# A change to a kernel

A Trainium2 kernel in Tile for eight cores. Each change is traced through the code before it is run; then its result is given, and at the end why.

## The inputs

From the reference program:

~~~python
D_MODEL = 1024
BATCH = 1
SEQ = 1024
DEPTH = 1
BRANCH_WIDTH = D_MODEL // 2
HEAD_DIM = 64
N_BRANCH = 4
CONV_WIDTH_A = BRANCH_WIDTH
CONV_K = 3
NSA_HEADS = BRANCH_WIDTH // HEAD_DIM
NSA_KV_GROUPS = 2
NSA_REP = NSA_HEADS // NSA_KV_GROUPS
NSA_WIDTH = NSA_HEADS * HEAD_DIM
KV_WIDTH = NSA_KV_GROUPS * HEAD_DIM
CMP_BLOCK = 32
CMP_STRIDE = 16
SLC_BLOCK = 64
SLC_TOPN = 16
WIN = 512
Q_BLOCK = 128
NEG = -1e30
FORCE = 1e6
POOL_WINDOWS = (2, 4, 8, 16)
POOL_GROUPS = len(POOL_WINDOWS)
POOL_GROUP_DIM = BRANCH_WIDTH // POOL_GROUPS
POOL_WIDTH = BRANCH_WIDTH
SGU_CHUNK = 128
SGU_GROUPS = 4
SGU_WIDTH = BRANCH_WIDTH
SGU_GROUP_DIM = SGU_WIDTH // SGU_GROUPS
D_FF = 2816
FF_CONV_K = 3
RMS_EPS = 1e-6
IN_SPLITS = (CONV_WIDTH_A, CONV_WIDTH_A, CONV_WIDTH_A, NSA_WIDTH, 6 * KV_WIDTH, 3 * NSA_HEADS,
             POOL_WIDTH, 2 * SGU_WIDTH, N_BRANCH * D_MODEL)
N_IN = sum(IN_SPLITS)
kernel_name = 'hybrid_gated_parallel_mixer'
_drawn_inputs = setup_float32
def setup_float32(seed: int = 0) -> dict:
    key = jax.random.key(0)
    k = jax.random.split(key, 20)
    f32 = jnp.float32
    nrm = lambda kk, shape: jax.random.normal(kk, shape, f32)
    L = DEPTH
    return {
        'x': nrm(k[0], (BATCH, SEQ, D_MODEL)),
        'norm1_g': 1.0 + 0.1 * nrm(k[1], (L, D_MODEL)),
        'w_in': nrm(k[2], (L, D_MODEL, N_IN)) * D_MODEL ** -0.5,
        'conv_a_w': nrm(k[3], (L, CONV_K, CONV_WIDTH_A)) * CONV_K ** -0.5,
        'qk_norm_g': 1.0 + 0.1 * nrm(k[4], (L, 4, HEAD_DIM)),
        'cmp_pe': 0.5 * nrm(k[5], (L, 2, CMP_BLOCK, HEAD_DIM)),
        'cmp_w1': nrm(k[6], (L, 2, CMP_BLOCK * HEAD_DIM, HEAD_DIM)) * (CMP_BLOCK * HEAD_DIM) ** -0.5,
        'cmp_w2': nrm(k[7], (L, 2, HEAD_DIM, HEAD_DIM)) * HEAD_DIM ** -0.5,
        'pool_w': nrm(k[8], (L, POOL_GROUPS, POOL_GROUP_DIM, POOL_GROUP_DIM)) * POOL_GROUP_DIM ** -0.5,
        'pool_scale': 1.0 + 0.1 * nrm(k[9], (L, POOL_WIDTH)),
        'sgu_norm_g': 1.0 + 0.1 * nrm(k[10], (L, SGU_WIDTH)),
        'sgu_w': nrm(k[11], (L, SGU_GROUPS, SGU_CHUNK, SGU_CHUNK)) * SGU_CHUNK ** -0.5,
        'sgu_b': 1.0 + 0.1 * nrm(k[12], (L, SGU_GROUPS, SGU_CHUNK)),
        'w_branch': nrm(k[13], (L, N_BRANCH, BRANCH_WIDTH, D_MODEL)) * BRANCH_WIDTH ** -0.5,
        'w_o': nrm(k[14], (L, D_MODEL, D_MODEL)) * D_MODEL ** -0.5,
        'norm2_g': 1.0 + 0.1 * nrm(k[15], (L, D_MODEL)),
        'w_up': nrm(k[16], (L, D_MODEL, 2 * D_FF)) * D_MODEL ** -0.5,
        'conv_ff_w': nrm(k[17], (L, FF_CONV_K, D_FF)) * FF_CONV_K ** -0.5,
        'w_down': nrm(k[18], (L, D_FF, D_MODEL)) * D_FF ** -0.5,
    }
def setup_float32(seed=0):
    import zlib
    import numpy as np
    out = dict(_drawn_inputs(seed))
    spreads = {}
    factors = {'qk_norm_g': 8.0, 'sgu_norm_g': 2.76}
    for name, (base, spread) in spreads.items():
        noise = np.random.default_rng([zlib.crc32(name.encode()), seed]).standard_normal(out[name].shape)
        drawn = base * np.exp(spread * noise) if base else spread * noise
        out[name] = __import__('jax').numpy.asarray(drawn.astype(out[name].dtype))
    for name, factor in factors.items():
        out[name] = (out[name] * factor).astype(out[name].dtype)
    return out
def setup_inputs():
    return {k: jnp.asarray(v).astype(jnp.bfloat16) for k, v in setup_float32(0).items()}
~~~

## The kernel

This version passes the check below. Parts that the changes do not touch are left out, as marked.

~~~python
import ml_dtypes
import numpy as np
from contextlib import ExitStack
from concourse import bass, mybir
F32 = mybir.dt.float32
BF = mybir.dt.bfloat16
ACT = mybir.ActivationFunctionType
OP = mybir.AluOpType
AX = mybir.AxisListType
GROUPS = [list(range(8))]
NEG = -1e30
def input_shard_spec():
    c = ("core_a", "core_b", "hbm")
    return {"conv_ff_w": (None, None, c), "conv_a_w": (None, None, c)}
def _consts():
    p = np.arange(128)[:, None]
    f = np.arange(128)[None, :]
    ident = (p == f).astype(np.float32)
    mu = np.where(f > p, NEG, 0.0)
    mut = np.where(p > f, NEG, 0.0)
    me = np.where(f <= p, NEG, 0.0)
    met = np.where(p <= f, NEG, 0.0)
# ... lines 23 to 40 left out
def kernel(tc, ins, outs):
    nc = tc.nc
    out = outs[0]
    V, S, PE, PL = nc.vector, nc.scalar, nc.tensor, nc.gpsimd
# ... lines 45 to 47 left out
    d_main = nc.inline_tensor(bf(main_np), name="c_main")
# ... lines 49 to 51 left out
    pid = nc.sync.partition_id()
    x2d = ins["x"][0]
    w_in = ins["w_in"][0]
# ... lines 55 to 58 left out
    def dma(o, i, eng=None, chain=0, after=None):
        ins_ = (eng or nc.sync).dma_start(out=o, in_=i)
        if after is not None:
            tc.add_manual_dep(ins_.ins, after.ins.name, dep, reason="behind the exchange")
        if chain:
            if len(wq) >= chain:
                tc.add_manual_dep(ins_.ins, wq[-chain].ins.name, dep, reason="throttle")
            wq.append(ins_)
        return ins_
    CH = 3
    with ExitStack() as es:
        cst = es.enter_context(tc.sbuf_pool(name="cst", bufs=1))
        wp = es.enter_context(tc.sbuf_pool(name="wp", bufs=14))
        p1 = ExitStack()
        wk = p1.enter_context(tc.sbuf_pool(name="wk", bufs=1))
# ... lines 74 to 76 left out
        def mmt(nm="mm"):
            return pp.tile([128, 512], F32, name=nm, tag="mm", bufs=6)
        def tpt(nm="tp"):
            return pp.tile([128, 1024], BF, name=nm, tag="tp", bufs=1)
        xt = cst.tile([128, 1024], BF, name="xt")
        ident = cst.tile([128, 128], BF, name="ident")
        prg = cst.tile([8, 128], BF, name="prg")
        g1t = cst.tile([128, 8], F32, name="g1t")
        dma(prg[:], ins["norm1_g"][0].rearrange("(k p) -> k p", p=128), eng=nc.scalar)
        dma(ident[:], d_ident[:, :], eng=nc.scalar)
        dma(xt[:], x2d[bass.ds(pid * 128, 128), :])
        prow = cst.tile([64, 128], BF, name="prow")
        prf = cst.tile([128, 64], F32, name="prf")
        V.memset(prow[:], 0.0)
        mhalf = cst.tile([128, 8], F32, name="mhalf")
        PL.memset(mhalf[:], -0.5)
        def whalf(nm):
            return wp.tile([128, 2048], BF, name=nm, tag="W")
        def wcols(nm, c0, n):
            r = []
            for u in range(2):
                v_ = whalf("%s_%d" % (nm, u))[:, 0:4 * n].rearrange("p (k n) -> p k n", k=4)
                dma(v_, w_in[512 * u:512 * u + 512, bass.ds(c0, n) if not isinstance(c0, int) else slice(c0, c0 + n)].rearrange("(k p) n -> p k n", p=128), chain=CH)
                r += [v_[:, k, :] for k in range(4)]
            return r
        w_kva = wcols("w_kva", 2048, 512)
        w_kvb = wcols("w_kvb", 2560, 280)
        w_q = wcols("w_q", 1536, 512)
        for r0, src in ((8, ins["norm2_g"][0].rearrange("(k p) -> k p", p=128)),
                        (16, ins["sgu_norm_g"][0].rearrange("(k p) -> k p", p=128)),
                        (20, ins["pool_scale"][0].rearrange("(k p) -> k p", p=128))):
            dma(prow[r0:r0 + src.shape[0], :], src)
        dma(prow[32:36, 0:64], ins["qk_norm_g"][0])
        for u in range(2):
            dma(prow[36:39, 64 * u:64 * u + 64], ins["conv_a_w"][0])
        aux = cst.tile([128, 28], F32, name="aux")
        dma(aux[:], d_aux[bass.ds(pid * 128, 128), :])
        anyv = aux[:, 0:8]
        R1 = cst.tile([128, 8, 262], BF, name="R1")
        R2 = cst.tile([128, 8, 384], BF, name="R2")
        H = cst.tile([128, 8, 8, 128], BF, name="H")
        TG = cst.tile([128, 8, 4, 128], BF, name="TG")
        ACr = cst.tile([128, 8, 128], BF, name="ACr")
        OB = cst.tile([128, 8, 64], BF, name="OB")
        KC = cst.tile([67, 128], BF, name="KC")
        RX = R1[0:2, :, 0:128]
        ARs = [R2[:, :, 128 * a:128 * a + 128] for a in range(3)]
        cc1 = es.enter_context(tc.collective(
            replica_groups=GROUPS, shared_outs=[R1[:], R2[:], H[:], TG[:], ACr[:], OB[:]], sems=15))
        dma(R2[64:67, :, :], d_krows[:, :].rearrange("a (r f) -> a r f", r=8))
        dma(KC[64:67, :], d_kc[:, :])
        def xchg(cc, i, dst, src, acq, **kw):
            inc = cc.remote_dma_broadcast_einops(dst, src, remote_sem=cc.sems[i], **kw)
            cc.wait_inc(cc.sems[i], inc, acquire=acq)
        A2A = dict(rearrange="R p S f -> S p R f")
        AG = dict(repeat="R p f -> S p R f")
        w1bd = wk.tile([128, 32, 128], BF, name="w1bd", tag="Pm0")
        V.memset(w1bd[0:64, :, 64:128], 0.0)
        PL.memset(w1bd[64:128, :, 0:64], 0.0)
        wac = cst.tile([128, 8, 5, 64], BF, name="wac")
        for i, c0 in enumerate((512, 1024, 0, 2840)):
            dma(wac[:, :, i, :], w_in[:, bass.ds(pid * 64 + c0, 64)].rearrange("(k p) n -> p k n", p=128))
        PL.tensor_copy(wac[:, :, 4, :], wac[:, :, 2, :])
        cmain = cst.tile([128, 5 * 128 + 512 + 1024], BF, name="cmain")
        dma(cmain[:, 0:640], d_main[:, 0:640])
        MU, MUT, ME, MET, TRIL = [cmain[:, i * 128:(i + 1) * 128] for i in range(5)]
        MC = cmain[:, 640:1152].rearrange("p (i n) -> p i n", i=8)
        MCT = cmain[:, 1152:2176]
        pe_n = cst.tile([32, 2, 64], BF, name="pe_n")
        dma(pe_n[:], ins["cmp_pe"][0].rearrange("j l d -> l j d"))
        w2t = cst.tile([128, 128], BF, name="w2t")
        V.memset(w2t[:], 0.0)
        for j in range(2):
            dma(w2t[64 * j:64 * j + 64, 64 * j:64 * j + 64], ins["cmp_w2"][0, j])
        order = [0, 2, 3, 1]
        tp = tpt()
        PE.transpose(tp[:, 0:8], prg[:], ident[0:8, 0:8])
        V.tensor_copy(g1t[:], tp[:, 0:8])
        g1 = g1t[:].unsqueeze(2)
        xT = cst.tile([128, 8, 128], BF, name="xT")
        tp = pp.tile([128, 1024], BF, name="tpx", tag="o", bufs=1)
        for k in range(8):
            PE.transpose(tp[:, k * 128:(k + 1) * 128], xt[:, k * 128:(k + 1) * 128], ident[:])
        for u in range(2):
            V.tensor_tensor(out=xT[:, 4 * u:4 * u + 4, :], in0=tp[:, 512 * u:512 * u + 512].rearrange("p (k s) -> p k s", k=4),
                            in1=g1[:, 4 * u:4 * u + 4].to_broadcast([128, 4, 128]), op=OP.mult)
        st = cst.tile([128, 2], F32, name="st")
        rst = cst.tile([128, 2], F32, name="rst")
        junk = wk.tile([128, 1024], BF, name="junk", tag="t2")
        S.activation(junk[:], xt[:], ACT.Square, accum_out=st[:, 0:1])
        V.tensor_scalar(out=st[:, 1:2], in0=st[:, 0:1], scalar1=1.0 / 1024, scalar2=1e-6, op0=OP.mult, op1=OP.add)
        PL.tensor_tensor(out=rst[:, 0:1], in0=st[:, 1:2], in1=mhalf[:, 0:1], op=OP.pow)
        r0 = rst[:, 0:1]
        epsq = cst.tile([128, 1], F32, name="epsq")
        V.tensor_scalar(out=epsq[:], in0=st[:, 1:2], scalar1=1e-6, scalar2=None, op0=OP.mult)
        V.tensor_scalar(out=rst[:, 1:2], in0=r0, scalar1=-1.0, scalar2=None, op0=OP.mult)
        hn = wk.tile([128, 1024], BF, name="hn", tag="t1")
        V.tensor_scalar(out=hn[:], in0=xt[:], scalar1=r0, scalar2=None, op0=OP.mult)
# ... lines 175 to 177 left out
        hT = cst.tile([128, 8, 128], BF, name="hT")
# ... lines 179 to 181 left out
        cvn = wk.tile([128, 2, 2, 64], BF, name="cvn")
# ... lines 183 to 189 left out
        B1 = wk.tile([128, 8, 262], BF, name="B1", tag="B1")
        B2 = wk.tile([64, 8, 384], BF, name="B2", tag="B2")
# ... lines 192 to 194 left out
        tpc = pp.tile([128, 1024], BF, name="tpc", tag="o", bufs=1)
# ... lines 196 to 199 left out
        sq = wk.tile([128, 12, 64], F32, name="sq")
# ... lines 201 to 204 left out
        ge = wk.tile([128, 24], F32, name="ge")
# ... lines 206 to 210 left out
        V.tensor_scalar(out=ge[:], in0=ge[:], scalar1=1.0, scalar2=None, op0=OP.add)
# ... lines 212 to 217 left out
        rq = cst.tile([128, 12], F32, name="rq")
        tp = tpt("tppr")
        PE.transpose(tp[:, 0:64], prow[:], ident[0:64, 0:64])
        V.tensor_copy(prf[:], tp[:, 0:64])
        V.tensor_scalar(out=prf[0:64, 32:33], in0=prf[0:64, 32:33], scalar1=0.125, scalar2=None, op0=OP.mult)
        def rsq(a, b):
            V.tensor_reduce(out=rq[:, a:b], in_=sq[:, a:b, :], axis=AX.X, op=OP.add)
            V.tensor_scalar(out=rq[:, a:b], in0=rq[:, a:b], scalar1=1.0 / 64, scalar2=epsq[:], op0=OP.mult, op1=OP.add)
            PL.tensor_tensor(out=rq[:, a:b], in0=rq[:, a:b], in1=mhalf[:, 0:b - a], op=OP.pow)
        qn = wk.tile([128, 8, 64], BF, name="qn")
        kn = wk.tile([128, 4, 64], BF, name="kn")
        rsq(8, 12)
        V.tensor_tensor(out=kn[:, 0:2, :], in0=kva[:, 256:384].rearrange("p (g d) -> p g d", g=2),
                        in1=rq[:, 8:10].unsqueeze(2).to_broadcast([128, 2, 64]), op=OP.mult)
        V.tensor_tensor(out=kn[:, 2:4, :], in0=kvb[:, 0:128].rearrange("p (g d) -> p g d", g=2),
                        in1=rq[:, 10:12].unsqueeze(2).to_broadcast([128, 2, 64]), op=OP.mult)
        S.activation(sq[:, 0:8, :], qps[:].rearrange("p (h d) -> p h d", h=8), ACT.Square)
        rsq(0, 8)
# ... lines 236 to 238 left out
        for i in range(4):
            ty, g = i // 2, i % 2
            o_, i_ = B2[:, 4 * g:4 * g + 4, 128 + 128 * ty:256 + 128 * ty], tpk[0:64, i * 128:(i + 1) * 128].unsqueeze(1).to_broadcast([64, 4, 128])
            V.tensor_scalar(out=o_, in0=i_, scalar1=prf[0:64, 34 + ty:35 + ty], scalar2=None, op0=OP.mult)
        V.tensor_tensor(out=qn[:], in0=qps[:].rearrange("p (h d) -> p h d", h=8),
                        in1=rq[:, 0:8].unsqueeze(2).to_broadcast([128, 8, 64]), op=OP.mult)
        tpq = pp.tile([128, 1024], BF, name="tpq", tag="o", bufs=1)
        for h in range(8):
            PE.transpose(tpq[0:64, h * 128:(h + 1) * 128], qn[:, h, :], ident[:])
        S.activation(B2[:, :, 0:128], tpq[0:64, :].rearrange("p (h s) -> p h s", h=8), ACT.Copy, scale=prf[0:64, 32:33])
        xchg(cc1, 1, R2[0:64], B2[:], [R2[0:64]], **A2A)
        w1c = whalf("w1c")[:].rearrange("p (l f) -> p l f", l=32)
        for j in range(2):
            dma(w1c[64 * j:64 * j + 64], ins["cmp_w1"][0, j].rearrange("(l d) f -> d l f", d=64), chain=CH, after=cc1.last_trigger)
        dma(cmain[:, 640:2176], d_main[:, 640:2176], chain=CH)
        poolw = cst.tile([128, 8, 128], BF, name="poolw")
        swn = cst.tile([128, 4, 128], BF, name="swn")
        bB = cst.tile([128, 4, 128], BF, name="bB")
        wsv = wcols("wsv", 3864, 512)
        wsu = wcols("wsu", 3352, 512)
        wm = wcols("wm", pid * 512 + 4376, 512)
        dma(swn[:], ins["sgu_w"][0].rearrange("g t s -> t g s"))
        dma(bB[:].rearrange("p g t -> p (g t)"), ins["sgu_b"][0].rearrange("g t -> (g t)").unsqueeze(0).to_broadcast([128, 512]))
        dma(poolw[64:128], ins["pool_w"][0].rearrange("g (u c) d -> c (g u) d", u=2))
        hid = wk.tile([128, 64], BF, name="hid")
        def cmp_head():
            S.copy(w1bd[0:64, :, 0:64], w1c[0:64])
            V.tensor_copy(w1bd[64:128, :, 64:128], w1c[64:128])
            peT = cst.tile([128, 32], BF, name="peT")
            tpp = tpt("tpp")
            PE.transpose(tpp[:, 0:32], pe_n[:].rearrange("l j d -> l (j d)"), ident[0:32, 0:32])
            V.tensor_copy(peT[:], tpp[:, 0:32])
            yield
            pb = mmt("pb")
            for l in range(32):
                PE.matmul(pb[:, 0:1], w1bd[:, l, :], peT[:, l:l + 1], start=l == 0, stop=l == 31)
            peb = cst.tile([128, 1], F32, name="peb")
            V.tensor_copy(peb[:], pb[:, 0:1])
            yield
            CT = wk.tile([128, 1024], BF, name="CT", tag="pl")
            V.tensor_copy(CT[:].rearrange("p (r s) -> p r s", r=8), R1[:, :, 0:128])
            hc = mmt("hc")
            for l in range(32):
                PE.matmul(hc[:, 0:63], w1bd[:, l, :], CT[:, l:l + 16 * 62 + 1:16], start=l == 0, stop=l == 31)
            ct = wk.tile([128, 64], F32, name="ct")
            ce = wk.tile([128, 64], F32, name="ce")
            V.tensor_scalar(out=ct[:, 0:63], in0=hc[:, 0:63], scalar1=peb[:], scalar2=None, op0=OP.add)
            S.activation(ce[:, 0:63], ct[:, 0:63], ACT.Exp, scale=-1.0)
            V.tensor_scalar(out=ce[:, 0:63], in0=ce[:, 0:63], scalar1=1.0, scalar2=None, op0=OP.add)
            V.reciprocal(ce[:, 0:63], ce[:, 0:63])
            V.tensor_mul(hid[:, 0:63], ct[:, 0:63], ce[:, 0:63])
            yield
        VC = wk.tile([128, 65], BF, name="VC")
        kcs = wk.tile([64, 64], F32, name="kcs")
        rk = cst.tile([64, 2], F32, name="rk")
        kcn = wk.tile([64, 64], BF, name="kcn")
        PL.memset(VC[:], 0.0)
        PL.memset(VC[:, 64:65], 1.0)
        PL.memset(KC[0:64, :], 0.0)
        def cmp_tail():
            kvc = mmt("kvc")
            PE.matmul(kvc[0:63, 0:128], hid[:, 0:63], w2t[:], start=True, stop=True)
            V.tensor_copy(VC[0:63, 0:64], kvc[0:63, 64:128])
            S.activation(kcs[0:63, :], kvc[0:63, 0:64], ACT.Square, accum_out=rk[0:63, 0:1])
            V.tensor_scalar(out=rk[0:63, 1:2], in0=rk[0:63, 0:1], scalar1=1.0 / 64, scalar2=1e-6, op0=OP.mult, op1=OP.add)
            PL.tensor_tensor(out=rk[0:63, 0:1], in0=rk[0:63, 1:2], in1=mhalf[0:63, 0:1], op=OP.pow)
            V.tensor_scalar(out=kcn[0:63, :], in0=kvc[0:63, 0:64], scalar1=rk[0:63, 0:1], scalar2=None, op0=OP.mult)
            yield
            yield
            tpkc = tpt("tpkc")
            PE.transpose(tpkc[0:64, 0:63], kcn[0:63, :], ident[0:63, 0:63])
            V.tensor_scalar(out=KC[0:64, 0:63], in0=tpkc[0:64, 0:63], scalar1=prf[0:64, 33:34], scalar2=None, op0=OP.mult)
            yield
        OS = wk.tile([128, 8, 64], BF, name="OS")
        def qT(i):
            return R2[0:67, i, 0:128]
        def smax_chunk(i, typ, j0, j1, dst):
            ps = mmt("smx")
            n = (j1 - j0) * 128
            masks = []
            if j1 - 1 == i:
                masks.append((MU, (i - j0) * 128))
            if typ == 1 and j0 == i - 4:
                masks.append((ME, 0))
            PE.matmul(ps[:, 0:n], qT(i), R2[0:67, j0:j1, 128 + 128 * typ:256 + 128 * typ],
                      start=True, stop=not masks)
            for a, (m, o) in enumerate(masks):
                PE.matmul(ps[:, o:o + 128], ident[:], m, start=False, stop=a == len(masks) - 1)
            V.tensor_reduce(out=dst, in_=ps[:, 0:n], axis=AX.X, op=OP.max)
        pms = [None, None]
        NMXs = [None, None]
        def att_max(hb):
            pms[hb] = pm = wk2.tile([128, 4, 3, 2], F32, name="pm")
            NMXs[hb] = NMX = wk2.tile([128, 4, 67], BF, name="NMX")
            PL.memset(NMX[:, :, 0:64], 0.0)
            for qi in range(4):
                i = 4 * hb + qi
                for typ in range(2):
                    lo = 0 if typ == 0 else max(0, i - 4)
                    if hb == 0:
                        smax_chunk(i, typ, lo, i + 1, pm[:, qi, typ, 0:1])
                    else:
                        mid = 4 if typ == 0 else lo + 3
                        smax_chunk(i, typ, lo, mid, pm[:, qi, typ, 0:1])
                        smax_chunk(i, typ, mid, i + 1, pm[:, qi, typ, 1:2])
                    yield
        def att_neg(hb):
            pm, NMX = pms[hb], NMXs[hb]
            nch = 1 + hb
            psc = mmt("psc")
            for qi in range(4):
                i = 4 * hb + qi
                PE.matmul(psc[:, qi * 64:(qi + 1) * 64], qT(i), KC[:, 0:64], start=True, stop=False)
                PE.matmul(psc[:, qi * 64:(qi + 1) * 64], ident[:], MC[:, i, :], start=False, stop=True)
            V.tensor_reduce(out=NMX[:, :, 66:67], in_=psc[:, 0:256].rearrange("p (q n) -> p q n", q=4),
                            axis=AX.X, op=OP.max, negate=True)
            V.tensor_reduce(out=NMX[:, :, 64:66], in_=pm[:, :, 0:2, 0:nch], axis=AX.X, op=OP.max, negate=True)
            yield
            pn = mmt("pn")
            for qi in range(4):
                PE.matmul(pn[0:67, qi * 128:(qi + 1) * 128], NMX[:, qi, :], ident[:], start=True, stop=True)
            V.tensor_copy(R2[64:67, 4 * hb:4 * hb + 4, 0:128], pn[64:67, :].rearrange("p (q s) -> p q s", q=4))
            yield
        Pms = [None, None]
        Pcs = [None, None]
        def att_exp(hb):
            Pms[hb] = Pm = wk.tile([128, 2, 4 * hb + 4, 512], BF, name="Pm%d" % hb, tag="Pm%d" % hb)
            Pcs[hb] = Pc = wk2.tile([128, 512], BF, name="Pc")
            for j in range(4 * hb + 4):
                for typ in range(2):
                    i0 = max(j, 4 * hb)
                    i1 = 4 * hb + 4 if typ == 0 else min(4 * hb + 4, j + 5)
                    if i1 <= i0:
                        continue
                    a, b = (i0 - 4 * hb) * 128, (i1 - 4 * hb) * 128
                    ps = mmt("sT")
                    masks = []
                    if i0 == j:
                        masks.append((MUT, a))
                    if typ == 1 and i1 == j + 5:
                        masks.append((MET, b - 128))
                    PE.matmul(ps[:, a:b], R2[0:67, j, 128 + 128 * typ:256 + 128 * typ], R2[0:67, i0:i1, 0:128],
                              start=True, stop=not masks)
                    for c, (m, o) in enumerate(masks):
                        PE.matmul(ps[:, o:o + 128], ident[:], m, start=False, stop=c == len(masks) - 1)
                    S.activation(Pm[:, typ, j, a:b], ps[:, a:b], ACT.Exp)
                    yield
            ps = mmt("sTc")
            PE.matmul(ps[:], KC[:], R2[0:67, 4 * hb:4 * hb + 4, 0:128], start=True, stop=False)
            PE.matmul(ps[:], ident[:], MCT[:, 512 * hb:512 * hb + 512], start=False, stop=True)
            S.activation(Pc[:], ps[:], ACT.Exp)
            yield
        def att_pv(hb):
            Pm, Pc = Pms[hb], Pcs[hb]
            for qp in range(2):
                po = pp.tile([128, 2, 3, 65], F32, name="po", tag="o", bufs=1)
                i0 = 4 * hb + 2 * qp
                for u in range(2):
                    i = i0 + u
                    qs = slice((2 * qp + u) * 128, (2 * qp + u + 1) * 128)
                    for typ in range(2):
                        lo = 0 if typ == 0 else max(0, i - 4)
                        for j in range(lo, i + 1):
                            PE.matmul(po[:, u, 1 + typ, :], Pm[:, typ, j, qs], R1[:, j, 128 + 65 * typ:193 + 65 * typ],
                                      start=j == lo, stop=j == i)
                    PE.matmul(po[:, u, 0, :], Pc[:, qs], VC[:], start=True, stop=True)
                    yield
                cf = wk2.tile([128, 2, 3], F32, name="cf")
                V.reciprocal(cf[:], po[:, :, :, 64])
                V.tensor_mul(cf[:], cf[:], R1[:, i0:i0 + 2, 258:261])
                V.tensor_mul(cf[:, :, 0:1], cf[:, :, 0:1], anyv[:, i0:i0 + 2].unsqueeze(2))
                ow = wk2.tile([128, 2, 3, 64], F32, name="ow")
                V.tensor_tensor(out=ow[:].rearrange("p u b d -> p (u b) d"),
                                in0=po[:].rearrange("p u b d -> p (u b) d")[:, :, 0:64],
                                in1=cf[:].rearrange("p u b -> p (u b)").unsqueeze(2).to_broadcast([128, 6, 64]), op=OP.mult)
                oo = wk2.tile([128, 2, 64], F32, name="oo")
                PL.tensor_add(oo[:], ow[:, :, 0, :], ow[:, :, 1, :])
                PL.tensor_add(OS[:, i0:i0 + 2, :], oo[:], ow[:, :, 2, :])
                yield
        brT = [None] * 4
        def br_d():
            tpw = tpt("tpw")
            for g in range(4):
                PE.transpose(tpw[:, g * 128:(g + 1) * 128], swn[:, g, :], ident[:])
            WT = cst.tile([128, 4, 128], BF, name="WT")
            V.tensor_tensor(out=WT[:], in0=tpw[:, 0:512].rearrange("p (g t) -> p g t", g=4),
                            in1=TRIL.unsqueeze(1).to_broadcast([128, 4, 128]), op=OP.mult)
            psv, psu = mmt("psv"), mmt("psu")
            for k in range(8):
                PE.matmul(psv[:], hM[k], wsv[k], start=k == 0, stop=k == 7)
                if k % 4 == 3:
                    yield
            for c in range(4):
                for k in range(8):
                    PE.matmul(psu[:, c * 128:(c + 1) * 128], wsu[k][:, c * 128:(c + 1) * 128], hM[k], start=k == 0, stop=k == 7)
                yield
            vg = wk.tile([128, 512], F32, name="vg")
            S.activation(vg[:], psv[:], ACT.Gelu)
            uT = wk.tile([128, 4, 128], BF, name="uT")
            S.activation(uT[:].rearrange("p c s -> p (c s)"), psu[:], ACT.Gelu)
            ms = cst.tile([128, 4], F32, name="ms")
            vsq = wk.tile([128, 512], BF, name="vsq")
            S.activation(vsq[:], vg[:], ACT.Square, accum_out=ms[:, 0:1])
            V.tensor_scalar(out=ms[:, 1:2], in0=ms[:, 0:1], scalar1=1.0 / 512, scalar2=1e-6, op0=OP.mult, op1=OP.add)
            PL.tensor_tensor(out=ms[:, 2:3], in0=ms[:, 1:2], in1=mhalf[:, 0:1], op=OP.pow)
            vb = wk.tile([128, 512], BF, name="vb")
            V.tensor_scalar(out=vb[:], in0=vg[:], scalar1=ms[:, 2:3], scalar2=None, op0=OP.mult)
            yield
            yield
            ps = mmt("pmix")
            for g in range(4):
                PE.matmul(ps[:, g * 128:(g + 1) * 128], vb[:, g * 128:(g + 1) * 128], WT[:, g, :], start=True, stop=True)
            mx = wk.tile([128, 4, 128], F32, name="mx")
            for g in range(4):
                V.scalar_tensor_tensor(out=mx[:, g, :], in0=ps[:, g * 128:(g + 1) * 128], scalar=prf[:, 16 + g:17 + g],
                                       in1=bB[:, g, :], op0=OP.mult, op1=OP.add)
            odT = cst.tile([128, 4, 128], BF, name="odT")
            V.tensor_mul(odT[:], mx[:], uT[:])
            brT[3] = odT
            yield
        ACs = wk.tile([128, 8, 128], BF, name="ACs")
        def br_ac():
            ub = wk.tile([128, 514], F32, name="ub")
            pl = wk.tile([128, 528], F32, name="pl", tag="pl")
            V.memset(ub[0:64, 0:2], 0.0)
            V.memset(pl[64:128, 0:16], 0.0)
            abp = []
            for hb in range(2):
                p_ca, p_bp = mmt("pca"), mmt("pbp")
                lo, hi = slice(0, 64), slice(64, 128)
                me_, ot = (lo, hi) if hb == 0 else (hi, lo)
                for k in range(8):
                    PE.matmul(p_ca[:], wac[:, k, 0:2, :], H[:, 4 * hb:4 * hb + 4, k, :], start=k == 0, stop=k == 7)
                    if k % 4 == 3:
                        yield
                ac = wk.tile([128, 512], F32, name="ac")
                S.copy(ac[me_], p_ca[ot])
                V.tensor_tensor(out=ub[me_, 2:514], in0=p_ca[me_], in1=ac[me_], op=OP.mult)
                if hb == 0:
                    S.copy(ub[hi, 0:2], ub[lo, 512:514])
                for k in range(8):
                    PE.matmul(p_bp[:], wac[:, k, 2 + hb:4 + hb, :], H[:, 4 * hb:4 * hb + 4, k, :], start=k == 0, stop=k == 7)
                    if k % 4 == 3:
                        yield
                S.copy(pl[ot, 16:528], p_bp[ot])
                if hb == 0:
                    S.copy(pl[lo, 0:16], pl[hi, 512:528])
                if hb == 0:
                    ab = wk.tile([128, 512], F32, name="ab")
                    S.copy(ab[lo], p_bp[lo])
                else:
                    abp.append(p_bp)
            y = wk.tile([128, 512], F32, name="ya")
            V.tensor_scalar(out=y[:], in0=ub[:, 0:512], scalar1=prf[:, 36:37], scalar2=None, op0=OP.mult)
            V.scalar_tensor_tensor(out=y[:], in0=ub[:, 1:513], scalar=prf[:, 37:38], in1=y[:], op0=OP.mult, op1=OP.add)
            V.scalar_tensor_tensor(out=y[:], in0=ub[:, 2:514], scalar=prf[:, 38:39], in1=y[:], op0=OP.mult, op1=OP.add)
            V.tensor_tensor(out=ACs[0:64, 0:4, :].rearrange("p r s -> p (r s)"), in0=ab[0:64], in1=y[0:64], op=OP.mult)
            V.tensor_tensor(out=ACs[0:64, 4:8, :].rearrange("p r s -> p (r s)"), in0=abp[0][64:128], in1=y[64:128], op=OP.mult)
            t1 = wk.tile([128, 528], F32, name="t1", tag="t1")
            t2 = wk.tile([128, 528], F32, name="t2", tag="t2")
            PL.tensor_add(t1[:, 1:528], pl[:, 1:528], pl[:, 0:527])
            for a_, b_, s_, c_ in ((t2, t1, 2, 8), (t1, t2, 4, 9), (t2, t1, 8, 10)):
                n0 = 2 * s_ - 1
                V.scalar_tensor_tensor(out=a_[:, n0:528], in0=b_[:, n0 - s_:528 - s_], scalar=aux[:, c_:c_ + 1],
                                       in1=b_[:, n0:528], op0=OP.mult, op1=OP.add)
            sc_ = wk.tile([128, 16], F32, name="sc_")
            V.tensor_tensor(out=sc_[64:128], in0=t2[64:128, 16:32], in1=aux[64:128, 12:28], op=OP.mult)
            V.scalar_tensor_tensor(out=ACs[64:128, 0:4, :].rearrange("p r s -> p (r s)"), in0=t2[64:128, 16:528],
                                   scalar=aux[64:128, 11:12], in1=pl[64:128, 16:528], op0=OP.mult, op1=OP.subtract)
            V.tensor_tensor(out=ACs[64:128, 0, 0:16], in0=sc_[64:128], in1=pl[64:128, 16:32], op=OP.subtract)
            V.scalar_tensor_tensor(out=ACs[64:128, 4:8, :].rearrange("p r s -> p (r s)"), in0=t2[0:64, 16:528],
                                   scalar=aux[0:64, 11:12], in1=pl[0:64, 16:528], op0=OP.mult, op1=OP.subtract)
            xchg(cc1, 3, ACr[:], ACs[:], [ACr[:]], **A2A)
            yield
        def gates(i):
            TS = wk.tile([128, 8, 2, 128], BF, name="TS%d" % i, tag="B%d" % (i + 1))
            for b in range(2):
                for hb in range(2):
                    ps = mmt("pg")
                    for k in range(8):
                        PE.matmul(ps[:], wm[k][:, (2 * i + b) * 128:(2 * i + b + 1) * 128], H[:, 4 * hb:4 * hb + 4, k, :], start=k == 0, stop=k == 7)
                        if k % 4 == 3:
                            yield
                    S.activation(TS[:, 4 * hb:4 * hb + 4, b, :], ps[:].rearrange("p (r s) -> p r s", r=4), ACT.Tanh, scale=0.5)
            xchg(cc1, 4 + i, TG[:, :, 2 * i:2 * i + 2, :].rearrange("p r b s -> p r (b s)"), TS[:].rearrange("p r b s -> p r (b s)"), [TG[:]], **A2A)
            yield
        def post_ac():
            oaT = cst.tile([128, 4, 128], BF, name="oaT")
            for u in range(2):
                V.tensor_copy(oaT[64 * u:64 * u + 64], ACr[0:64, u:8:2, :])
            brT[0] = oaT
            ps = mmt("pc")
            for r in range(8):
                PE.matmul(ps[:, (r // 2) * 128:(r // 2 + 1) * 128], poolw[64:128, r, :], ACr[64:128, r, :],
                          start=r % 2 == 0, stop=r % 2 == 1)
            ocT = cst.tile([128, 4, 128], BF, name="ocT")
            V.tensor_tensor(out=ocT[:], in0=ps[:].rearrange("p (g s) -> p g s", g=4),
                            in1=prf[:, 20:24].unsqueeze(2).to_broadcast([128, 4, 128]), op=OP.mult)
            brT[2] = ocT
            yield
        M = cst.tile([128, 8, 128], F32, name="M")
        Mb = cst.tile([128, 8, 128], BF, name="Mb")
        tms = cst.tile([128, 2, 4, 128], F32, name="tms")
        wbs = {}
        def load_wb(br):
            r = []
            for u in range(2):
                v_ = whalf("wb%d%d" % (br, u))[:].rearrange("p (k n) -> p k n", k=2)
                dma(v_, ins["w_branch"][0, br, 256 * u:256 * u + 256, :].rearrange("(k p) n -> p k n", p=128), chain=CH)
                r += [v_[:, 0, :], v_[:, 1, :]]
            wbs[br] = r
        def merge(n_):
            br = order[n_]
            wb = wbs[br]
            for dh in range(2):
                pb_ = mmt("pbr")
                for dt_ in range(4):
                    for k in range(4):
                        c0 = (4 * dh + dt_) * 128
                        PE.matmul(pb_[:, dt_ * 128:(dt_ + 1) * 128], wb[k][:, c0:c0 + 128], brT[br][:, k, :], start=k == 0, stop=k == 3)
                yield
                g_ = TG[:, 2 * br + dh, :, :]
                p4 = pb_[:].rearrange("p (d s) -> p d s", d=4)
                ms_ = M[:, 4 * dh:4 * dh + 4, :]
                if n_ == 0:
                    V.scalar_tensor_tensor(out=ms_, in0=g_, scalar=1.0, in1=p4, op0=OP.add, op1=OP.mult)
                else:
                    tm = tms[:, dh]
                    V.scalar_tensor_tensor(out=tm, in0=g_, scalar=1.0, in1=p4, op0=OP.add, op1=OP.mult)
                    dst = Mb[:, 4 * dh:4 * dh + 4, :] if n_ == 3 else ms_
                    (V if n_ == 3 else PL).tensor_add(dst, ms_, tm)
        for br in order:
            load_wb(br)
        wo = []
        for hf in range(2):
            r = []
            for u in range(2):
                v_ = whalf("wo%d%d" % (hf, u))[:].rearrange("p (k n) -> p k n", k=4)
                dma(v_, ins["w_o"][0, 512 * u:512 * u + 512, 512 * hf:512 * hf + 512].rearrange("(k p) n -> p k n", p=128), chain=CH)
                r += [v_[:, k, :] for k in range(4)]
            wo.append(r)
        def chain_(*gs):
            for g in gs:
                yield from g
        def run(main, fill, every):
            n = 0
            for _ in main:
                n += 1
                if n % every == 0:
                    next(fill, None)
        def mix(a_, b_, na=1, nb=1):
            for n_, _ in enumerate(a_):
                if n_ % na == na - 1:
                    for _i in range(nb):
                        next(b_, None)
        fill = chain_(br_ac(), br_d(), gates(0), gates(1), post_ac(), merge(0), merge(1), merge(2))
        mix(chain_(att_max(0), cmp_head(), att_max(1), cmp_tail()), fill)
        mix(chain_(att_neg(0), att_neg(1)), fill)
        mix(chain_(att_exp(0), att_pv(0), att_exp(1), att_pv(1)), fill, 2)
        xchg(cc1, 6, OB[:], OS[:], [OB[:]], **A2A)
        for _ in fill:
            pass
        obT = cst.tile([128, 4, 128], BF, name="obT")
# ... lines 602 to 608 left out
        wu = wf.tile([128, 8, 2, 352], BF, name="wu")
        for i in range(2):
            dma(wu[:, :, i, :], w_up[:, bass.ds(pid * 352 + 2816 * i, 352)].rearrange("(k p) n -> p k n", p=128), chain=CH)
        FO = H[:].rearrange("p r k s -> p r (k s)").rearrange("p r (h f) -> p r h f", h=2)
        for _ in merge(3):
            pass
        x2 = wf.tile([128, 1024], F32, name="x2")
        x2b = wf.tile([128, 1024], BF, name="x2b")
        jk2 = wf.tile([128, 1024], BF, name="jk2")
        s2 = cst.tile([128, 8], F32, name="s2")
        x2T = wf.tile([128, 8, 128], BF, name="x2T")
        ones2 = cst.tile([2, 128], BF, name="ones2")
        V.memset(ones2[:], 1.0)
        for hf in range(2):
# ... lines 623 to 630 left out
            V.tensor_tensor(out=x2T[:, 4 * hf:4 * hf + 4, :], in0=tp2[:, 0:512].rearrange("p (k s) -> p k s", k=4),
                            in1=prf[:, 8 + 4 * hf:12 + 4 * hf].unsqueeze(2).to_broadcast([128, 4, 128]), op=OP.mult)
            V.scalar_tensor_tensor(out=x2[:, cs], in0=ps[:], scalar=0.5, in1=xt[:, cs], op0=OP.mult, op1=OP.add)
            S.activation(jk2[:, cs], x2[:, cs], ACT.Square, accum_out=s2[:, hf:hf + 1])
            xchg(cc1, 7 + hf, H[:, :, 4 * hf:4 * hf + 4, :].rearrange("p r k s -> p r (k s)"),
                 x2T[:, 4 * hf:4 * hf + 4, :].rearrange("p k s -> p (k s)"), [H[:]], **AG)
        h2_sent = cc1.last_trigger
        V.tensor_add(s2[:, 2:3], s2[:, 0:1], s2[:, 1:2])
        V.tensor_scalar(out=s2[:, 3:4], in0=s2[:, 2:3], scalar1=1.0 / 1024, scalar2=1e-6, op0=OP.mult, op1=OP.add)
        PL.tensor_tensor(out=s2[:, 4:5], in0=s2[:, 3:4], in1=mhalf[:, 0:1], op=OP.pow)
        rhl = cst.tile([128, 2], BF, name="rhl")
        V.tensor_copy(rhl[:, 0:1], s2[:, 4:5])
        V.tensor_sub(rhl[:, 1:2], s2[:, 4:5], rhl[:, 0:1])
        pr = mmt("pr")
        PE.matmul(pr[0:2, 0:128], rhl[:], ident[:], start=True, stop=True)
        rr = cst.tile([2, 128], BF, name="rr")
        V.tensor_copy(rr[:], pr[0:2, 0:128])
        xchg(cc1, 9, RX, rr[:], [RX], **AG)
        ps1.close()
        ps2 = es.enter_context(tc.psum_pool(name="ps2", bufs=1, reuse_waits="tile"))
        MT = ((0, 128), (128, 128), (256, 96))
        cfw = cst.tile([128, 3, 3], BF, name="cfw")
        cff = cst.tile([128, 3, 3], F32, name="cff")
        V.memset(cfw[:], 0.0)
        for a, (m0, mn) in enumerate(MT):
            dma(cfw[0:mn, a, :], ins["conv_ff_w"][0, :, m0:m0 + mn].rearrange("j p -> p j"))
        V.tensor_copy(cff[:], cfw[:])
        wd = []
        wd_r = w_down.rearrange("(r q) n -> q r n", r=8)
        for a, (m0, mn) in enumerate(MT):
            r = []
            for i in range(4):
                v_ = whalf("wd%d%d" % (a, i))[:].rearrange("p (r n) -> p r n", r=2)
                dma(v_[0:mn], wd_r[m0:m0 + mn, 2 * i:2 * i + 2, :], chain=CH, after=h2_sent)
                r += [v_[:, 0, :], v_[:, 1, :]]
            wd.append(r)
        dn = [ps2.tile([128, 512], F32, name="dn%d" % i) for i in range(2)]
        RB = wf.tile([128, 1024], F32, name="RB")
        def fmm(nm):
            return ps2.tile([128, 512], F32, name=nm, tag="fmm", bufs=6)
        banks = {}
        def up_mm(a, hb, kh):
            m0, mn = MT[a]
            if kh == 0:
                banks[a, hb] = (fmm("fg"), fmm("fu"))
            for u in range(2):
                for k in range(4):
                    PE.matmul(banks[a, hb][u][0:mn, :], wu[:, 4 * kh + k, u, m0:m0 + mn], H[:, 4 * hb:4 * hb + 4, 4 * kh + k, :],
                              start=kh == 0 and k == 0, stop=kh == 1 and k == 3)
        gss, ATs = {}, {}
        def up_tail(a, hb):
            m0, mn = MT[a]
            pg, pu = banks[a, hb]
            if hb == 0:
                gss[a] = wf.tile([128, 1026], F32, name="gs", bufs=2)
                ATs[a] = wf.tile([128, 8, 128], BF, name="AT", bufs=2)
# ... lines 687 to 690 left out
            y = wf.tile([128, 512], F32, name="fy", bufs=2)
# ... lines 692 to 694 left out
            sy = wf.tile([128, 512], F32, name="fsy", bufs=2)
# ... lines 696 to 700 left out
        def down(a, hf):
            mn = MT[a][1]
            for r in range(8):
                PE.matmul(dn[hf][:], ARs[a][0:mn, r, :], wd[a][r][0:mn, hf * 512:(hf + 1) * 512],
                          start=a == 0 and r == 0, stop=a == 2 and r == 7)
# ... lines 706 to 715 left out
        for hb in range(2):
# ... lines 717 to 721 left out
        for hb in range(2):
# ... lines 723 to 727 left out
        for hf in range(2):
            down(2, hf)
            fin = wf.tile([128, 512], BF, name="fin%d" % hf)
# ... lines 731 to 734 left out
~~~

## The check

Each version is built for the chip and then run in the instruction-level simulator with its race detector on. The run must end, and the outputs must be finite and agree with the reference within bounds. A version can fail by a data race, a semaphore race, a deadlock, NaN or inf, wrong values, a read of memory that it has not written, or a refusal by the build. The simulator fills memory that was never written with NaN and refuses most reads of bytes that still belong to an earlier tile. Tile gives a tile its slot at its first write; tiles of one tag take their slots in the order in which the code first writes them, while other ready work may be reordered; a deadlock over slots is found when the kernel is built.

## Change 1, to the kernel above

~~~diff
--- before.py
+++ after.py
@@ -92,16 +92,16 @@
         PL.memset(mhalf[:], -0.5)
         def whalf(nm):
             return wp.tile([128, 2048], BF, name=nm, tag="W")
-        def wcols(nm, c0, n):
+        def wcols(nm, c0, n, ch=CH, after=None):
             r = []
             for u in range(2):
                 v_ = whalf("%s_%d" % (nm, u))[:, 0:4 * n].rearrange("p (k n) -> p k n", k=4)
-                dma(v_, w_in[512 * u:512 * u + 512, bass.ds(c0, n) if not isinstance(c0, int) else slice(c0, c0 + n)].rearrange("(k p) n -> p k n", p=128), chain=CH)
+                dma(v_, w_in[512 * u:512 * u + 512, bass.ds(c0, n) if not isinstance(c0, int) else slice(c0, c0 + n)].rearrange("(k p) n -> p k n", p=128), chain=ch, after=after)
                 r += [v_[:, k, :] for k in range(4)]
             return r
-        w_kva = wcols("w_kva", 2048, 512)
-        w_kvb = wcols("w_kvb", 2560, 280)
-        w_q = wcols("w_q", 1536, 512)
+        w_kva = wcols("w_kva", 2048, 512, 0)
+        w_kvb = wcols("w_kvb", 2560, 280, 0)
+        w_q = wcols("w_q", 1536, 512, 0)
         for r0, src in ((8, ins["norm2_g"][0].rearrange("(k p) -> k p", p=128)),
                         (16, ins["sgu_norm_g"][0].rearrange("(k p) -> k p", p=128)),
                         (20, ins["pool_scale"][0].rearrange("(k p) -> k p", p=128))):
@@ -118,11 +118,13 @@
         TG = cst.tile([128, 8, 4, 128], BF, name="TG")
         ACr = cst.tile([128, 8, 128], BF, name="ACr")
         OB = cst.tile([128, 8, 64], BF, name="OB")
-        KC = cst.tile([67, 128], BF, name="KC")
+        KC = cst.tile([128, 128], BF, name="KC")
         RX = R1[0:2, :, 0:128]
         ARs = [R2[:, :, 128 * a:128 * a + 128] for a in range(3)]
         cc1 = es.enter_context(tc.collective(
             replica_groups=GROUPS, shared_outs=[R1[:], R2[:], H[:], TG[:], ACr[:], OB[:]], sems=15))
+        V.memset(R2[64:128, :, :], 0.0)
+        V.memset(KC[:], 0.0)
         dma(R2[64:67, :, :], d_krows[:, :].rearrange("a (r f) -> a r f", r=8))
         dma(KC[64:67, :], d_kc[:, :])
         def xchg(cc, i, dst, src, acq, **kw):
@@ -136,7 +138,6 @@
         wac = cst.tile([128, 8, 5, 64], BF, name="wac")
         for i, c0 in enumerate((512, 1024, 0, 2840)):
             dma(wac[:, :, i, :], w_in[:, bass.ds(pid * 64 + c0, 64)].rearrange("(k p) n -> p k n", p=128))
-        PL.tensor_copy(wac[:, :, 4, :], wac[:, :, 2, :])
         cmain = cst.tile([128, 5 * 128 + 512 + 1024], BF, name="cmain")
         dma(cmain[:, 0:640], d_main[:, 0:640])
         MU, MUT, ME, MET, TRIL = [cmain[:, i * 128:(i + 1) * 128] for i in range(5)]
@@ -247,19 +248,20 @@
             PE.transpose(tpq[0:64, h * 128:(h + 1) * 128], qn[:, h, :], ident[:])
         S.activation(B2[:, :, 0:128], tpq[0:64, :].rearrange("p (h s) -> p h s", h=8), ACT.Copy, scale=prf[0:64, 32:33])
         xchg(cc1, 1, R2[0:64], B2[:], [R2[0:64]], **A2A)
+        a2a2 = cc1.last_trigger
         w1c = whalf("w1c")[:].rearrange("p (l f) -> p l f", l=32)
         for j in range(2):
-            dma(w1c[64 * j:64 * j + 64], ins["cmp_w1"][0, j].rearrange("(l d) f -> d l f", d=64), chain=CH, after=cc1.last_trigger)
-        dma(cmain[:, 640:2176], d_main[:, 640:2176], chain=CH)
+            dma(w1c[64 * j:64 * j + 64], ins["cmp_w1"][0, j].rearrange("(l d) f -> d l f", d=64), chain=CH, after=a2a2)
+        dma(cmain[:, 640:2176], d_main[:, 640:2176], chain=CH, after=a2a2)
         poolw = cst.tile([128, 8, 128], BF, name="poolw")
         swn = cst.tile([128, 4, 128], BF, name="swn")
         bB = cst.tile([128, 4, 128], BF, name="bB")
-        wsv = wcols("wsv", 3864, 512)
-        wsu = wcols("wsu", 3352, 512)
-        wm = wcols("wm", pid * 512 + 4376, 512)
-        dma(swn[:], ins["sgu_w"][0].rearrange("g t s -> t g s"))
-        dma(bB[:].rearrange("p g t -> p (g t)"), ins["sgu_b"][0].rearrange("g t -> (g t)").unsqueeze(0).to_broadcast([128, 512]))
-        dma(poolw[64:128], ins["pool_w"][0].rearrange("g (u c) d -> c (g u) d", u=2))
+        wsv = wcols("wsv", 3864, 512, after=a2a2)
+        wsu = wcols("wsu", 3352, 512, after=a2a2)
+        wm = wcols("wm", pid * 512 + 4376, 512, after=a2a2)
+        dma(swn[:], ins["sgu_w"][0].rearrange("g t s -> t g s"), after=a2a2)
+        dma(bB[:].rearrange("p g t -> p (g t)"), ins["sgu_b"][0].rearrange("g t -> (g t)").unsqueeze(0).to_broadcast([128, 512]), after=a2a2)
+        dma(poolw[64:128], ins["pool_w"][0].rearrange("g (u c) d -> c (g u) d", u=2), after=a2a2)
         hid = wk.tile([128, 64], BF, name="hid")
         def cmp_head():
             S.copy(w1bd[0:64, :, 0:64], w1c[0:64])
@@ -294,7 +296,6 @@
         kcn = wk.tile([64, 64], BF, name="kcn")
         PL.memset(VC[:], 0.0)
         PL.memset(VC[:, 64:65], 1.0)
-        PL.memset(KC[0:64, :], 0.0)
         def cmp_tail():
             kvc = mmt("kvc")
             PE.matmul(kvc[0:63, 0:128], hid[:, 0:63], w2t[:], start=True, stop=True)
@@ -311,7 +312,7 @@
             yield
         OS = wk.tile([128, 8, 64], BF, name="OS")
         def qT(i):
-            return R2[0:67, i, 0:128]
+            return R2[:, i, 0:128]
         def smax_chunk(i, typ, j0, j1, dst):
             ps = mmt("smx")
             n = (j1 - j0) * 128
@@ -320,7 +321,7 @@
                 masks.append((MU, (i - j0) * 128))
             if typ == 1 and j0 == i - 4:
                 masks.append((ME, 0))
-            PE.matmul(ps[:, 0:n], qT(i), R2[0:67, j0:j1, 128 + 128 * typ:256 + 128 * typ],
+            PE.matmul(ps[:, 0:n], qT(i), R2[:, j0:j1, 128 + 128 * typ:256 + 128 * typ],
                       start=True, stop=not masks)
             for a, (m, o) in enumerate(masks):
                 PE.matmul(ps[:, o:o + 128], ident[:], m, start=False, stop=a == len(masks) - 1)
@@ -377,14 +378,14 @@
                         masks.append((MUT, a))
                     if typ == 1 and i1 == j + 5:
                         masks.append((MET, b - 128))
-                    PE.matmul(ps[:, a:b], R2[0:67, j, 128 + 128 * typ:256 + 128 * typ], R2[0:67, i0:i1, 0:128],
+                    PE.matmul(ps[:, a:b], R2[:, j, 128 + 128 * typ:256 + 128 * typ], R2[:, i0:i1, 0:128],
                               start=True, stop=not masks)
                     for c, (m, o) in enumerate(masks):
                         PE.matmul(ps[:, o:o + 128], ident[:], m, start=False, stop=c == len(masks) - 1)
                     S.activation(Pm[:, typ, j, a:b], ps[:, a:b], ACT.Exp)
                     yield
             ps = mmt("sTc")
-            PE.matmul(ps[:], KC[:], R2[0:67, 4 * hb:4 * hb + 4, 0:128], start=True, stop=False)
+            PE.matmul(ps[:], KC[:], R2[:, 4 * hb:4 * hb + 4, 0:128], start=True, stop=False)
             PE.matmul(ps[:], ident[:], MCT[:, 512 * hb:512 * hb + 512], start=False, stop=True)
             S.activation(Pc[:], ps[:], ACT.Exp)
             yield
@@ -458,6 +459,7 @@
             yield
         ACs = wk.tile([128, 8, 128], BF, name="ACs")
         def br_ac():
+            S.copy(wac[:, :, 4, :], wac[:, :, 2, :])
             ub = wk.tile([128, 514], F32, name="ub")
             pl = wk.tile([128, 528], F32, name="pl", tag="pl")
             V.memset(ub[0:64, 0:2], 0.0)
@@ -489,7 +491,7 @@
                 else:
                     abp.append(p_bp)
             y = wk.tile([128, 512], F32, name="ya")
-            V.tensor_scalar(out=y[:], in0=ub[:, 0:512], scalar1=prf[:, 36:37], scalar2=None, op0=OP.mult)
+            S.activation(y[:], ub[:, 0:512], ACT.Copy, scale=prf[:, 36:37])
             V.scalar_tensor_tensor(out=y[:], in0=ub[:, 1:513], scalar=prf[:, 37:38], in1=y[:], op0=OP.mult, op1=OP.add)
             V.scalar_tensor_tensor(out=y[:], in0=ub[:, 2:514], scalar=prf[:, 38:39], in1=y[:], op0=OP.mult, op1=OP.add)
             V.tensor_tensor(out=ACs[0:64, 0:4, :].rearrange("p r s -> p (r s)"), in0=ab[0:64], in1=y[0:64], op=OP.mult)
@@ -592,7 +594,7 @@
                     for _i in range(nb):
                         next(b_, None)
         fill = chain_(br_ac(), br_d(), gates(0), gates(1), post_ac(), merge(0), merge(1), merge(2))
-        mix(chain_(att_max(0), cmp_head(), att_max(1), cmp_tail()), fill)
+        mix(chain_(cmp_head(), att_max(0), att_max(1), cmp_tail()), fill)
         mix(chain_(att_neg(0), att_neg(1)), fill)
         mix(chain_(att_exp(0), att_pv(0), att_exp(1), att_pv(1)), fill, 2)
         xchg(cc1, 6, OB[:], OS[:], [OB[:]], **A2A)
@@ -653,7 +655,7 @@
         cff = cst.tile([128, 3, 3], F32, name="cff")
         V.memset(cfw[:], 0.0)
         for a, (m0, mn) in enumerate(MT):
-            dma(cfw[0:mn, a, :], ins["conv_ff_w"][0, :, m0:m0 + mn].rearrange("j p -> p j"))
+            dma(cfw[0:mn, a, :], ins["conv_ff_w"][0, :, m0:m0 + mn].rearrange("j p -> p j"), after=h2_sent)
         V.tensor_copy(cff[:], cfw[:])
         wd = []
         wd_r = w_down.rearrange("(r q) n -> q r n", r=8)
~~~

### Trace

1. The diff, hunk by hunk.
 a. `wcols` gains `ch` and `after`; `w_kva`, `w_kvb` and `w_q` load with chain 0. Touches tag "W" and list `wq`.
 b. `KC` grows from 67 to 128 partitions; `V.memset(R2[64:128, :, :], 0.0)` and `V.memset(KC[:], 0.0)` are added before the two small DMAs.
 c. `PL.tensor_copy(wac[:, :, 4, :], ...)` leaves the front of the kernel.
 d. `a2a2` is named, and the loads of `cmain`, `wsv`, `wsu`, `wm`, `swn`, `bB` and `poolw` are placed behind it.
 e. `PL.memset(KC[0:64, :], 0.0)` is removed.
 f. The attention matmuls read 128 partitions of `R2` where they read 67.
 g. `S.copy(wac[:, :, 4, :], ...)` opens `br_ac`.
 h. The first product of `y` becomes a ScalarE activation.
 i. `cmp_head()` moves in front of `att_max(0)` in the first `mix`. Touches tags "pl" (pool `wk`, bufs=1), "mm" (bufs=6) and "tp".
 j. The `cfw` loads get `after=h2_sent`.

2. Hunk a. With chain 0 the six leading loads do not enter `wq`, so the first chained load is `w1c`, which finds `len(wq)` equal to 0. `wq[-chain]` is only read when `len(wq) >= chain`, so no index goes wrong. Tag "W" is still first written in the same order: 6 halves, `w1c`, then 2 each for `wsv`, `wsu` and `wm`, which is 13 of 14 slots before the first `wb` half. Unchanged.

3. Hunks b, e and f: is every byte of the new rows written before it is read? `R2[64:128]` is zeroed for all 8 x 384 columns, then rows 64:67 receive `d_krows` by a DMA that overlaps the memset and so follows it by Tile's dependency. Rows 0:64 come from `xchg(cc1, 1, R2[0:64], ...)`. Rows 67 to 127 are therefore zero on both operands, and they add 0 x 0. `KC` is zeroed whole, rows 64:67 then get `d_kc`, and `V.tensor_scalar(out=KC[0:64, 0:63], ...)` fills the keys. The removed PL memset covered rows 0:64, which `V.memset(KC[:], 0.0)` now covers.

4. Do the contraction lengths agree? `smax_chunk` pairs `R2[:, i, 0:128]` with `R2[:, j0:j1, ...]`, 128 and 128. `psc` pairs `qT(i)` with `KC[:, 0:64]`, 128 and 128. `sT` has both sides in `R2[:]`, and `sTc` pairs `KC[:]` with `R2[:, ...]`. No operand was left at 67. `att_neg` still writes rows 64:67 only. The memset starts at partition 64 for 64 partitions, and 61 more rows of `KC` cost no extra bytes per partition.

5. Hunk d: can an `after=a2a2` edge close a cycle? The second exchange sends `B2`, built from `w_q`, `w_kva`, `w_kvb` and `prow`, none of which is behind `a2a2`. `cmain[:, 0:640]` loads earlier, without the edge. The lines left out before the exchange are not printed, but the delayed tiles `poolw`, `swn`, `bB`, `wsv`, `wsu` and `wm` are created only after it. No cycle there.

6. Hunks c and g. Slot 4 of `wac` is read by `wac[:, k, 2 + hb:4 + hb, :]` with hb = 1, that is slots 3 and 4. `S.copy` is written at the head of `br_ac`, before that matmul, so the read has a writer. Both sides are bf16 in SBUF, which ScalarE may read and write.

7. Hunk h. `S.activation(y[:], ub[:, 0:512], ACT.Copy, scale=prf[:, 36:37])` takes a [128, 1] fp32 scale; the Trainium skill gives ACTIVATE as func(scale * in + bias) with per-partition pointer operands. It is the same product. Hunk j: `h2_sent` is assigned before the `cfw` loop. Both close.

8. Hunk i, with the generators run by hand. `mix(a_, b_)` takes one step of the main chain, then one of `fill`, which begins with `br_ac()`.
 - Main 1: `cmp_head` copies `w1bd`, transposes, writes `peT`, yields.
 - Fill 1: `br_ac` writes `V.memset(ub[0:64, 0:2], 0.0)` and `V.memset(pl[64:128, 0:16], 0.0)`. This is the first write of `pl`, tag "pl", and takes that tag's single slot. Then 4 matmuls into `p_ca`, its first write in tag "mm".
 - Main 2: `pb`, tag "mm", and `peb`.
 - Fill 2: the other 4 matmuls of `p_ca`.
 - Main 3: `CT = wk.tile([128, 1024], BF, name="CT", tag="pl")`, first written by `V.tensor_copy(CT[:]...`, then `hc`, first written by a matmul that reads `CT`.
 - Fill 3: `ac`, `ub`, then the first matmuls of `p_bp` for hb = 0.

9. Question: when can `CT` have its slot? Tag "pl" is in pool `wk` with bufs=1, and `pl` holds the slot from fill 1. A tile is released after all of its accessors. For `pl` these include `S.copy(pl[ot, 16:528], p_bp[ot])` for both values of hb, `PL.tensor_add(t1[:, 1:528], pl[:, 1:528], pl[:, 0:527])` and the last `V.scalar_tensor_tensor(out=ACs[64:128, 4:8, :]...`. All of them are written from fill 4 or later: `br_ac` yields 8 times in its matmuls (2 + 2 for each hb), so its tail stands in fill 9.

10. How did the order before the change stand? `att_max(0)` has 4 x 2 = 8 yields, so `CT` stood in main 11, after fill 9 had written the last reader of `pl`. There `CT` only waited for work written ahead of it. Now it waits for work written behind it.

11. Question: may the scheduler go past the stalled copy and run `br_ac` to its end? Other ready work may be reordered, so `CT` waiting is not by itself fatal. What must run next is `p_bp` of hb = 0. It is a tile of tag "mm", and tiles of one tag are first written in code order. The order here is `p_ca`, `pb`, `hc`, `p_bp`. So the first write of `p_bp` has to come after that of `hc`. The first matmul of `hc` reads `CT[:, l:l + 16 * 62 + 1:16]`, so it needs `CT` written.

12. The circle, in full. The `CT` copy waits for the release of `pl`. The release of `pl` waits for `S.copy(pl[ot, 16:528], p_bp[ot])`. That waits for the `p_bp` matmuls, whose first write waits behind `hc` in tag "mm". `hc` waits for `CT`. The six banks do not help: the number of free banks is not the obstacle, the order of first writes within the tag is. No other writer of `CT` and no other slot of tag "pl" exists in the printed lines.

13. Does an unprinted line open the circle? The parts left out before the exchange are written earlier and could only hold the "pl" slot longer; those in the feed-forward part come after the first `mix`. Neither changes the order `pl`, `CT`, `hc`, `p_bp`.

14. Weighing. Steps 2 to 7 show operands, writers and edges in order. Step 12 is a wait among slots that holds on every schedule, and it is met while the kernel is built, before any value is computed. The forecast is a deadlock over slots of tags "pl" and "mm", brought about by moving `cmp_head()` ahead of `att_max(0)`.

Verdict before the run: it deadlocks (chance of passing: 5 in 100).

### Result

The version deadlocked.

~~~text
concourse.bass_interp.DeadlockException: Deadlock detected!
Tile CT_418 (needed by I-419, InstTensorCopy from kernel.py::281) is waiting for a slot of tag 'pl' of pool 'wk' (bufs=1); all of that tag's slots are held by pl_370.
Tile wo00_354 (needed by I-355, InstDMACopy from kernel.py::60) is waiting for a slot of tag 'W' of pool 'wp' (bufs=14); all of that tag's slots are held by wb00_338, wb01_340, wb10_350, wb11_352, wb20_342, wb21_344, wb30_346, wb31_348, wm_0_319, wm_1_321, wsu_0_315, wsu_1_317, wsv_0_311, wsv_1_313.
If the tiles on a line above must be live at the same time, raise bufs= for their tag or give some of them another tag.
Core 0, ins I-357, InstDMACopy from kernel.py::60 deadlocked waiting for instruction I-355, InstDMACopy from kernel.py::60 to start in instruction I-357
Core 0, ins I-359, InstDMACopy from kernel.py::60 deadlocked waiting for instruction I-357, InstDMACopy from kernel.py::60 to start in instruction I-359
Core 0, ins I-421, InstMatmult from kernel.py::284 deadlocked waiting for instruction I-419, InstTensorCopy from kernel.py::281 to complete in instruction I-421
Core 0, ins I-422, InstMatmult from kernel.py::284 deadlocked waiting for instruction I-419, InstTensorCopy from kernel.py::281 to complete in instruction I-422
Core 0, ins I-422, InstMatmult from kernel.py::284 deadlocked waiting for instruction I-421, InstMatmult from kernel.py::284 to start in instruction I-422
Core 0, ins I-423, InstMatmult from kernel.py::284 deadlocked waiting for instruction I-422, InstMatmult from kernel.py::284 to start in instruction I-423
Core 0, ins I-424, InstMatmult from kernel.py::284 deadlocked waiting for instruction I-419, InstTensorCopy from concourse/ke
~~~

## Trying a fix

Step 12 found this fault: CT_418 is the `CT` of the copy at line 281, pl_370 the holder of tag 'pl', and line 284 is `hc`. The repair can supply `CT` a slot free before `br_ac` ends; tag "t2" adds no bytes and keeps `cmp_head()` first.

~~~diff
--- before.py
+++ after.py
@@ -278,5 +278,5 @@
             V.tensor_copy(peb[:], pb[:, 0:1])
             yield
-            CT = wk.tile([128, 1024], BF, name="CT", tag="pl")
+            CT = wk.tile([128, 1024], BF, name="CT", tag="t2")
             V.tensor_copy(CT[:].rearrange("p (r s) -> p r s", r=8), R1[:, :, 0:128])
             hc = mmt("hc")
~~~

The order in tag "t2" becomes `junk`, `CT`, `t2`. `junk` ends with its Square activation, and `CT` ends with `hc` in main 3, before `t2` is first written in fill 9. `CT` needs 2048 bytes per partition where `t2` already needs 2112, so the pool does not grow. The risks are an unprinted user of the tag and a fault hidden behind the deadlock, such as one in the widened `R2` reads; neither shows in the code. Chance of passing: 88 in 100.

The patched version passed the check.

The run confirms that the deadlock is gone and that no second fault stood behind it; the patched version was not run on a chip. The patch cures the fault and keeps `cmp_head()` first. In return, the first write of `t2` now has to wait for the matmuls of `hc`. A tag of its own for `CT` would remove that wait over the slot for 2048 more bytes per partition, if the pool has room. No run tested the other hunks alone.

## Why change 1 failed

The rule that decides the case comes from the check's description: tiles of one tag are first written in the order of the code. With a single slot in tag "pl", another tile of that tag whose first write stands between the first write and the last use of `pl` may wait, but nothing that `pl` still needs may wait on it.

Before the change `CT` came in main 11, after fill 9 had written the last use of `pl`. The eight yields of `att_max(0)` protected these lines.

On a chip. The build stops while the instructions are being ordered, so no program exists and nothing reaches a chip.

The trace in hindsight. The forecast was right, and by the cause the message reports. Step 11 decided it, and step 12 closed the circle. Step 9's bound, "written from fill 4 or later", is true but loose: fill 4 holds only the second half of the `p_bp` matmuls for hb = 0, and the copy out of `p_bp` into `pl` comes in fill 5. The circle is unaffected. Steps 5 and 13 rest partly on left-out lines. The message prints the wait for the slot of tag "pl" and the wait of `hc` for `CT`; the link through `p_bp` is recounted from the code. The message's other slot wait, of `wo00` in tag "W", is a consequence: its fourteen holders are read by `br_d`, `gates` and `merge`, which stand behind the stalled `br_ac` in the code, and the patched version passed with that tag unchanged. The other hunks stand in the patched version too, which passed with all of them in place; none was run alone.

To carry over. When a generator is moved earlier in an interleave, list for each tag it shares which tiles now hold the slots. If all slots are held, check whether any accessor that a holder still has to come needs the waiting tile, directly or through other waits or orders, such as the order of first writes in another tag. A single slot makes this easiest to hit, but more slots behave the same where all are held and no holder can be released without the waiting tile.
